# A change to a kernel

A Trainium2 kernel in raw Bass. Each change is traced through the code before it is run; then its result is given, and at the end why.

## The inputs

From the reference program:

~~~python
D_MODEL = 1024
BATCH = 1
SEQ = 256
DEPTH = 2
D_FF = 2816
CHUNK = 128
A_GROUPS = 8
A_GROUP_DIM = 128
A_WIDTH = A_GROUPS * A_GROUP_DIM
B_HEAD_DIM = 64
B_WIDTH = D_MODEL
B_HEADS = B_WIDTH // B_HEAD_DIM
DECAY_LORA = 64
AAA_LORA = 64
MV_LORA = 32
GATE_WIDTH = 2 * D_MODEL
SHIFT_WIDTH_FIRST = 3 * B_WIDTH + DECAY_LORA + AAA_LORA
SHIFT_WIDTH_REST = SHIFT_WIDTH_FIRST + MV_LORA
IN_WIDTH_FIRST = GATE_WIDTH + 2 * A_WIDTH + SHIFT_WIDTH_FIRST
IN_WIDTH_REST = GATE_WIDTH + 2 * A_WIDTH + SHIFT_WIDTH_REST
NORM_EPS = 1e-6
LN_EPS = 1e-5
GN_EPS = 64e-5
_first_inputs = first_inputs
_narrow_inputs = first_inputs
GRID_W = 64
CTX_LEN = 256
N_MIXERS = 3
HEAD_DIM = 64
ROPE_BASE = 10000.0
ROPE_PAIRS_PER_AXIS = HEAD_DIM // 4
Q_BLOCK = 128
NEG_INF = -1e30
DIFF_HEADS = D_MODEL // (2 * HEAD_DIM)
NA_HEADS = D_MODEL // HEAD_DIM
NA_KH_MAX = 8
NA_KW = 16
SWA_HEADS = D_MODEL // HEAD_DIM
SWA_KV_HEADS = SWA_HEADS // 4
SWA_WINDOW = 128
CONV_W = 3
def setup_inputs(seed=0):
    out = dict(first_inputs(seed))
    for name, value in second_inputs(seed + 1).items():
        if name != "x":
            out[name + "_2"] = value
    return out
def setup_inputs(seed=0):
    import zlib
    import numpy as np
    out = dict(_drawn_inputs(seed))
    spreads = {}
    factors = {'ada_b_2': 2.918,
     'norm_mix_2': 5.543,
     'ffn_conv_b_2': 7.887,
     'a_subln_2': 5.155,
     'b_rpb_2': 4.207}
    for name, (base, spread) in spreads.items():
        noise = np.random.default_rng([zlib.crc32(name.encode()), seed]).standard_normal(out[name].shape)
        drawn = base * np.exp(spread * noise) if base else spread * noise
        out[name] = __import__('jax').numpy.asarray(drawn.astype(out[name].dtype))
    for name, factor in factors.items():
        out[name] = (out[name] * factor).astype(out[name].dtype)
    return out
~~~

## The kernel

This version passes the check below. Parts that the changes do not touch are left out, as marked.

~~~python
from contextlib import ExitStack, contextmanager
import numpy as np
import concourse.bass as bass
from concourse import mybir
F32 = mybir.dt.float32
F32R = mybir.dt.float32r
ACT = mybir.ActivationFunctionType
ALU = mybir.AluOpType
AX = mybir.AxisListType
P = 128
D = 1024
T = 256
NT = T // P
KT = D // P
F = 2816
FT = F // P
LORA = 64
# ... lines 18 to 22 left out
UNIT = 2048
RAW, SPLIT = 2, 4
# ... lines 25 to 77 left out
G_ADA = G_BS + 16
G_SUB = G_ADA + 96
NCOL = G_SUB + 1
def stream_plan():
    plan, at = {}, 0
# ... lines 83 to 108 left out
    for j, (s, part, half) in enumerate(order):
# ... lines 110 to 116 left out
    def next(self, view, k=1):
        if self.i is None:
            self.base[view] = self.base.get(view, 0) + k
            return self.base[view]
        self.local[view] = self.local.get(view, 0) + k
        return self.i * self.per[view] + (self.base.get(view, 0) + self.local[view])
# ... lines 123 to 131 left out
def build(nc, wstream, wada, vecs, cols, consts, x_in, ctx_in, mus, lora, lort, wst, convw, cc, lam,
          toe, rope, window, out, mod_scr, vfirst_scr):
    ctx = ExitStack()
    with ctx:
# ... lines 136 to 148 left out
        w_hi = sb("w_hi", [P, SPLIT, UNIT], F32R)
        w_lo = sb("w_lo", [P, SPLIT, UNIT], F32R)
        ADW = sb("ADW", [P, ADA_SLOTS, UNIT], at=ring)
        X = sb("X", [P, NT, D])
        HA_hi, HA_lo = sb("HA_hi", [P, KT, T], F32R), sb("HA_lo", [P, KT, T], F32R)
        K_ = sb("K_", [P, NCONST])
        COL = sb("COL", [P, NCOL])
        SS = sb("SS", [P, 32])
        RS = sb("RS", [P, 32])
        ST = sb("ST", [P, 64])
# ... lines 159 to 174 left out
        HB_hi, HB_lo = ar("HB_hi", 78, [P, KT, T], F32R), ar("HB_lo", 86, [P, KT, T], F32R)
# ... lines 176 to 193 left out
        S, SG, ST_NEW = (ar(n, at, [P, 4, CHUNK]) for n, at in (("S", 50), ("SG", 52), ("ST_NEW", 53)))
# ... lines 195 to 199 left out
        QTX, QTC = ar("QTX", 8, [P, KT, T]), ar("QTC", 16, [P, KT, T])
# ... lines 201 to 204 left out
        SC = ar("SC", 0, [P, 2, 2, 512])
# ... lines 206 to 219 left out
        ACC = [ctx.enter_context(nc.psum_tensor(f"ACC{i}", [P, NT, 512], F32)) for i in range(2)]
# ... lines 221 to 228 left out
        names = ["land0", "land1", "ada_land0", "ada_land1", "ada_land2", "ada_land3",
# ... lines 230 to 242 left out
                 "o_ready", "o_copied", "o_free", "sc_free", "bias0", "bias1", "bias2", "bias_ready",
                 "bias_free", "win_land", "u_copy", "cv_ready", "cv_conv", "sg_ready", "hv_ready", "out_ready",
                 "out_land", "half_ready"]
        sem = {n: ctx.enter_context(nc.semaphore(n)) for n in names}
# ... lines 247 to 260 left out
        CHUNKS = (slice(0, CHUNK), slice(CHUNK, 2 * CHUNK))
        def side(ch, n):
            return CHUNKS[ch ^ n % 2]
        def place(n, at=0):
            return slice(at + CHUNK * (n // 2), at + CHUNK * (n // 2) + CHUNK)
        def four(t):
            return t.rearrange("p (n x) -> p n x", x=CHUNK)
# ... lines 268 to 281 stand in the diff
        def ident(n=P):
            return K_[0:n, C_ID:C_ID + n]
        def diag_of(s, first):
            return DIAG_X if first and s == 0 else DIAG
        def rates_of(s, first):
            return RB_X[:, :] if first and s == 0 else RB[:, s, :]
        @block.sync
        def _(eng):
# ... lines 290 to 293 left out
            def stream(a, b):
                for u in range(a, a + a % RAW):
                    eng.wait_ge(sem["lo_ready"], u + 1 - RAW)
                    eng.dma_start(raw[:, u % RAW, :], wstream[u]).then_inc(sem[f"land{u % RAW}"], 16)
                with eng.Fori((a + 1) // RAW, b // RAW) as i:
                    for s in range(RAW):
                        eng.wait_ge(sem["lo_ready"], i * RAW + (s + 1 - RAW))
                        eng.dma_start(raw[:, s, :], wstream[bass.ds(i * RAW + s, 1), :, :]
                                      .rearrange("a p n -> p (a n)")).then_inc(sem[f"land{s}"], 16)
                for u in range(b // RAW * RAW, b):
                    eng.wait_ge(sem["lo_ready"], u + 1 - RAW)
                    eng.dma_start(raw[:, u % RAW, :], wstream[u]).then_inc(sem[f"land{u % RAW}"], 16)
            def modulation(l):
                for n in range(ADA_UNITS):
                    if n < ADA_SLOTS:
                        eng.wait_ge(sem["unit_done"], PB_END[l] - SPLIT + n // 2 + 1)
# ... lines 310 to 324 left out
        def _(pe):
# ... lines 326 to 329 left out
            st = {"u": 0, "b": 0, "tp": 0, "at": 0}
            def mm(*a, **k):
                return pe.matmul(*a, skip_group_check=True, **k)
            def unit_wide(h_hi, h_lo, part, width=512, tiles=NT, mid=None):
                pe.wait_ge(sem["lo_ready"], c.next("lo_ready"))
                s, acc = st["u"] % SPLIT, ACC[st["b"] % 2]
                for k in range(4):
                    if k == 2 and part == 0 and mid:
                        mid()
                    cols_ = slice(512 * k, 512 * k + width)
                    for t in range(tiles):
                        a = h_hi[:, 4 * part + k, P * t:P * t + P]
                        al = h_lo[:, 4 * part + k, P * t:P * t + P]
                        mm(acc[:, t, 0:width], a, w_hi[:, s, cols_], start=part == 0 and k == 0, stop=False)
                        mm(acc[:, t, 0:width], a, w_lo[:, s, cols_], start=False, stop=False)
                        last = mm(acc[:, t, 0:width], al, w_hi[:, s, cols_], start=False, stop=part == 1 and k == 3)
                last.then_inc(sem["unit_done"], 1)
                st["u"] += 1
            def block_wide(h_hi, h_lo, fresh=False, between=None, **k):
                pe.wait_ge(sem[f"acc_free{st['b'] % 2}"], c.next(f"acc_free{st['b'] % 2}"))
                for part in range(2):
                    if part and between:
                        between()
# ... lines 353 to 358 stand in the diff
                acc = ACC[(st["b"] + n) % 2]
                cols_ = slice(1024 * k + 512 * n, 1024 * k + 512 * n + 512)
                for t in range(NT):
                    a, al = (z[:, 2 * j + k, P * t:P * t + P] for z in (FT_hi, FT_lo))
                    first, end = j == 0 and k == 0, j == FT // 2 - 1 and k == 1
                    mm(acc[:, t, :], a, w_hi[:, s, cols_], start=first, stop=False)
                    mm(acc[:, t, :], a, w_lo[:, s, cols_], start=False, stop=False)
                    last = mm(acc[:, t, :], al, w_hi[:, s, cols_], start=False, stop=end)
                return last
            def down(mid=None):
                for j in range(FT // 2 - 2):
                    pe.wait_ge(sem["feat_ready"], c.next("feat_ready"))
                    pe.wait_ge(sem["lo_ready"], c.next("lo_ready"))
                    for n in range(2):
                        if j == 0:
                            pe.wait_ge(sem[f"acc_free{(st['b'] + n) % 2}"], c.next(f"acc_free{(st['b'] + n) % 2}"))
                        for k in range(2):
                            last = down_part(j, k, n)
                    last.then_inc(sem["unit_done"], 1)
                    yield
                for j in (FT // 2 - 2, FT // 2 - 1):
                    pe.wait_ge(sem["feat_ready"], c.next("feat_ready"))
                    pe.wait_ge(sem["lo_ready"], c.next("lo_ready"))
# ... lines 382 to 384 left out
                for j in (FT // 2 - 2, FT // 2 - 1):
# ... lines 386 to 389 left out
                    last.then_inc(sem["unit_done"], 1)
                st["u"] += FT // 2
                st["b"] += 2
            def turn(src, n, dst=None, k0=0):
                pe.wait_ge(sem[f"tp_free{st['tp'] % 2}"], c.next(f"tp_free{st['tp'] % 2}"))
# ... lines 395 to 401 left out
            def features(src, wait):
# ... lines 403 to 430 left out
            def need_features(n=KT // 2):
                pe.wait_ge(sem["feat_ready"], c.next("feat_ready", n))
# ... lines 433 to 450 left out
            def mixer(l):
# ... lines 452 to 455 left out
                pe.wait_ge(sem[f"tp_free{st['tp'] % 2}"], c.next(f"tp_free{st['tp'] % 2}"))
# ... lines 457 to 468 left out
                def up(w, part):
                    for t in range(NT):
                        pe.wait_ge(sem[f"acc_free{st['b'] % 2}"], c.next(f"acc_free{st['b'] % 2}"))
# ... lines 472 to 476 left out
                def sums(t, tri):
                    if tri == C_TRIX:
                        pe.wait_ge(sem["sig_ready"], c.next("sig_ready"))
                    pe.wait_ge(sem[f"acc_free{st['b'] % 2}"], c.next(f"acc_free{st['b'] % 2}"))
# ... lines 481 to 517 left out
                for t in range(NT):
                    pe.wait_ge(sem[f"acc_free{st['b'] % 2}"], c.next(f"acc_free{st['b'] % 2}"))
# ... lines 520 to 696 left out
            def project(l):
                turned = turned_after(l)
                for j, (s, _, _) in enumerate(projections(l)):
                    if j == 6:
                        need_features()
                    block_wide(*((HB_hi, HB_lo) if s else (HA_hi, HA_lo)), fresh=j == 0,
                               between=first_scores if j + 1 == len(turned) else None)
                    if l and j == 0:
                        normed_features(XC, 1)
                    for _, _, (g, _) in turned[j]:
                        half_features(XN, "q_ready", g // 2)
                    if l == 0 and j in (1, 2):
                        normed_half(X, 0, j - 1, first=True)
            def pair_free(pair):
                pe.wait_ge(sem[f"acc_free{pair}"], c.next(f"acc_free{pair}", 0) + 1)
            def first_scores():
                for b in range(2):
                    pe.wait_ge(sem[f"tp_free{b}"], c.next(f"tp_free{b}", 0) + 1)
                st["z"] = (st["b"] + 1) % 2
                pair_free(st["z"])
                scores(0, 0, 0, 0)
            def scores(n, s, q, hp):
                keys = slice(T, 2 * T) if s else slice(0, 2 * T)
# ... lines 720 to 726 stand in the diff
                pe.wait_ge(sem["mix_ready"], c.next("mix_ready"))
                for hb in range(heads_):
                    pe.wait_ge(sem[f"tp_free{st['tp'] % 2}"], c.next(f"tp_free{st['tp'] % 2}"))
                    for k in range(nk):
                        last = pe.transpose(TP[st["tp"] % 2][:, P * k:P * k + P],
                                            (PRB if heads_ == 2 else PR)[:, n % 2, hb, P * k:P * k + P], ident())
                    last.then_inc(sem["tp_ready"], 1)
                    st["tp"] += 1
            def values(n, s, hp, heads_):
                nk, w = 2 if s else 4, P // heads_
                pe.wait_ge(sem["o_free"], c.next("o_free"))
                for hb in range(heads_):
                    pe.wait_ge(sem["at_ready"], c.next("at_ready"))
                    for k in range(nk):
                        kt = k if s == 0 else 2 + k
                        last = mm(M[n % 2][:, w * hb:w * hb + w], AT[:, st["at"] % 2, P * k:P * k + P],
                                  VV[:, kt, P * hp + w * hb:P * hp + w * hb + w], start=k == 0, stop=k == nk - 1)
                    st["at"] += 1
                last.then_inc(sem["o_ready"], 1)
            def head_feature(s, g):
                pe.wait_ge(sem["xn_ready"], c.next("xn_ready"))
                pe.wait_ge(sem[f"tp_free{st['tp'] % 2}"], c.next(f"tp_free{st['tp'] % 2}"))
                for k in range(2):
                    for t in range(NT):
                        last = pe.transpose(TP[st["tp"] % 2][:, (NT * k + t) * P:(NT * k + t + 1) * P],
# ... lines 752 to 760 stand in the diff
                scores(1, *PAIR_TURNS[1])
                scores(2, *PAIR_TURNS[2])
                for n in range(1, 33):
# ... lines 764 to 780 stand in the diff
                turns = [(0, q, hp) for q in range(NT) for hp in range(8)]
                turn_probs(0, 0, 2)
                pair_free(1 - st["z"])
                scores(1, *turns[1])
                scores(2, *turns[2])
# ... lines 786 to 792 left out
                need_features()
                c.next("x_half", 2)
                block_wide(HA_hi, HA_lo)
                block_wide(HA_hi, HA_lo, between=lambda: raw_half(0))
            def conv_ffn(l, s):
# ... lines 798 to 804 left out
                block_wide(HA_hi, HA_lo, fresh=True)
# ... lines 806 to 834 left out
        class Side:
# ... lines 836 to 840 left out
            def skip(self, units, blocks):
                self.pos += units
                self.b += blocks
# ... lines 844 to 846 left out
            def reached(self, units=2):
                self.pos += units
                return self.turn() + self.pos
            def pair(self):
                self.b += 1
                return ACC[(self.b - 1) % 2]
# ... lines 853 to 855 left out
            def acc_free(self):
                return sem[f"acc_free{(self.b - 1) % 2}"]
# ... lines 858 to 870 left out
        def _(act):
# ... lines 872 to 876 left out
            def split(n):
                for _ in range(min(n, NUNITS - e.u)):
                    (unit, land), s = arrival(e.u), e.u % SPLIT
                    act.wait_ge(sem[land], c.next(land, 16))
                    if e.u >= SPLIT:
                        act.wait_ge(sem["unit_done"], e.turn() + (e.u + 1 - SPLIT))
                    act.activation(w_hi[:, s, :], unit, ACT.Copy).then_inc(sem["hi_ready"], 1)
                    e.u += 1
# ... lines 885 to 937 left out
            def feature_hi(dst, gain=None):
# ... lines 939 to 942 left out
                else:
                    act.activation(dst, bank, ACT.Identity, scale=gain).then_inc(sem["hi_feat"], 1)
            def features_plain(hi, halves=(0, 1), gain=None):
                for h in halves:
                    for g in (2 * h, 2 * h + 1):
                        feature_hi(hi[:, 2 * g:2 * g + 2, :], gain)
            def swiglu(first=False, last=False):
# ... lines 950 to 952 left out
                def gate(b):
                    act.wait_ge(sem["unit_done"], e.reached())
# ... lines 955 to 977 left out
            def evacuate(dst, name, func=ACT.Identity, width=512, ahead=2):
                act.wait_ge(sem["unit_done"], e.reached())
# ... lines 980 to 983 left out
                act.drain().then_inc(e.acc_free(), 1)
# ... lines 985 to 990 left out
            def turned(n, p):
# ... lines 992 to 994 left out
            def wkv(l, n, between=None):
# ... lines 996 to 1022 left out
                for ch, rows in enumerate(CHUNKS):
                    act.wait_ge(sem["pp_ready"], c.next("pp_ready"))
                    act.activation(PM[rows, 0, :, :], four(M[0][rows, 0:256]), ACT.Copy).then_inc(sem["pm_even"], 1)
# ... lines 1026 to 1030 left out
            def mixer(l):
# ... lines 1032 to 1035 left out
                if l == 0:
                    act.wait_ge(sem["lam_ready"], c.next("lam_ready"))
                    act.activation(ST[:, 20:22], ST[:, 18:20], ACT.Exp).then_inc(sem["lam_exp"], 1)
# ... lines 1039 to 1052 left out
                for part in range(2):
                    rows = slice(LORA * part, LORA * part + LORA)
# ... lines 1055 to 1064 left out
                def sigmoid(dst, name):
                    for t in range(NT):
# ... lines 1067 to 1070 left out
                        act.drain().then_inc(e.acc_free(), 1)
# ... lines 1072 to 1075 left out
                if l:
                    act.wait_ge(sem["lo_ready"], PB_END[l])
# ... lines 1078 to 1080 left out
                def factors(*signs):
# ... lines 1082 to 1090 left out
                    act.drain().then_inc(e.acc_free(), 1)
# ... lines 1092 to 1116 left out
                features_plain(HA_hi, (0,))
                e.skip(2, 1)
                split(2)
                features_plain(HA_hi, (1,))
                for j in range(2):
                    e.skip(2, 1)
                    split(2)
                features_plain(HB_hi, (0,))
                e.skip(2, 1)
                split(2)
                features_plain(HB_hi, (1,))
                e.skip(2, 1)
                split(2)
                e.skip(2, 1)
            def project(l):
# ... lines 1132 to 1135 left out
                    for n in range(3):
                        load_bias(n)
                    modulated(l, 0, 1)
                turned = turned_after(l)
                for j, (s, part, half) in enumerate(projections(l)):
# ... lines 1141 to 1147 stand in the diff
                        act.activation(VV[:, 2 * s:2 * s + 2, 512 * half:512 * half + 512], acc[:, :, :], ACT.Copy)
                        act.drain().then_inc(e.acc_free(), 1)
                    elif s:
                        act.wait_ge(sem["unit_done"], e.reached())
                        acc = e.pair()
                        act.activation(cols(XN, half), acc[:, :, :], ACT.Copy)
                        act.drain().then_inc(e.acc_free(), 1)
                        act.drain().then_inc(sem["q_ready"], 1)
                    else:
# ... lines 1157 to 1164 stand in the diff
                for g in groups:
                    act.wait_ge(sem["tp_ready"], c.next("tp_ready"))
                    bank = e.bank()
                    dst = (QTC if s else QTX)[:, 2 * g:2 * g + 2, :] if part == Q_PART else \
                        KTT[:, 2 * g:2 * g + 2, T * s:T * s + T]
                    act.activation(dst, bank[:, :].rearrange("p (k n) -> p k n", n=T), ACT.Copy,
                                   scale=SCALE if part == Q_PART else 1.0)
                    act.drain().then_inc(e.tp_free(), 1)
            def load_bias(n):
                q, hp = n // 8, n % 8
                for r in range(2):
                    dy = 3 - (2 * q + r)
                    act.dma_start(BIAS[64 * r:64 * r + 64, n % 3, :, :],
                                  toe[hp, :, :, dy:dy + 4, :].rearrange("q h k c -> q h (k c)")) \
                        .then_inc(sem[f"bias{n % 3}"], 16)
            def turned_probs(n, nk, at):
                act.wait_ge(sem["tp_ready"], c.next("tp_ready"))
                bank = e.bank()
                act.activation(AT[:, at % 2, 0:nk * P], bank[:, 0:nk * P], ACT.Copy).then_inc(sem["at_ready"], 1)
                act.drain().then_inc(e.tp_free(), 1)
            def exps(n, nk, biased):
                st0 = 8 * (n % 2)
# ... lines 1187 to 1193 stand in the diff
                    if not biased:
                        act.drain().then_inc(sem["sc_free"], 1)
            def attend_pair():
                def outputs(n):
                    s, q, hp = PAIR_TURNS[n]
                    act.wait_ge(sem["o_copied"], c.next("o_copied"))
                    act.activation(OUTJ[:, :], head_out(s, q, hp)[:, 0, :], ACT.Square,
                                   accum_out=SS[:, turn_column(n):turn_column(n) + 1])
                    if n in (OWN_LAST, 31):
                        act.drain().then_inc(sem["ss_ready"], 1)
                keys = [2 if s else 4 for s, _, _ in PAIR_TURNS]
                turned_probs(0, 4, 0)
                exps(1, keys[1], False)
                for n in range(1, 33):
                    if n < 31:
                        exps(n + 1, keys[n + 1], False)
                    outputs(n - 1)
                    if n < 32:
                        turned_probs(n, keys[n], n)
                    if n == SCALE_AT:
# ... lines 1214 to 1227 stand in the diff
                split(2)
                modulated(0, 1, 0, (2, 3))
                e.skip(2, 1)
                split(2)
            def attend():
                def outputs(n):
                    q, hp = n // 8, n % 8
                    act.wait_ge(sem["o_ready"], c.next("o_ready"))
                    for hb in range(2):
                        k = 32 + 2 * (n % 4) + hb
                        act.activation(XN[:, q, P * hp + HD * hb:P * hp + HD * hb + HD], M[n % 2][:, HD * hb:HD * hb + HD],
                                       ACT.Identity, scale=ST[:, k:k + 1]).then_inc(sem["o_copied"], 1)
                    act.drain().then_inc(sem["o_free"], 1)
                for hb in range(2):
                    turned_probs(0, 4, hb)
# ... lines 1243 to 1260 left out
            def conv_ffn(l, s):
# ... lines 1262 to 1268 left out
                def up(b):
                    act.wait_ge(sem["unit_done"], e.reached())
                    acc = e.pair()
                    act.activation(US[:, b % 2, :, :], acc[:, :, :], ACT.Copy).then_inc(sem["u_copy"], 1)
                    act.drain().then_inc(e.acc_free(), 1)
# ... lines 1274 to 1330 left out
        def _(dve):
# ... lines 1332 to 1336 left out
            def split(n):
                for _ in range(min(n, NUNITS - e.u)):
                    (unit, _), s = arrival(e.u), e.u % SPLIT
                    dve.wait_ge(sem["hi_ready"], c.next("hi_ready"))
                    dve.tensor_tensor(w_lo[:, s, :], unit, w_hi[:, s, :].bitcast(F32),
                                      ALU.subtract).then_inc(sem["lo_ready"], 1)
                    e.u += 1
            tt, ts, stt = dve.tensor_tensor, dve.tensor_scalar, dve.scalar_tensor_tensor
            vec = {"n": 0}
            def vector():
                s = vec["n"] % 2
                vec["n"] += 1
                dve.wait_ge(sem[f"bc{s}"], c.next(f"bc{s}", 16))
                return BC[:, s, :]
# ... lines 1351 to 1364 left out
            def feature_lo(dst, dst_hi, gain=None):
# ... lines 1366 to 1370 left out
                else:
                    stt(dst, bank, gain, dst_hi.bitcast(F32), ALU.mult, ALU.subtract).then_inc(sem["feat_ready"], 1)
                dve.drain().then_inc(e.tp_free(), 1)
            def features_plain(hi, lo, halves=(0, 1), gain=None):
                for h in halves:
                    for g in (2 * h, 2 * h + 1):
                        feature_lo(lo[:, 2 * g:2 * g + 2, :], hi[:, 2 * g:2 * g + 2, :], gain)
# ... lines 1378 to 1413 left out
            def swiglu(gain, residual=None, last=False):
# ... lines 1415 to 1417 left out
                def hidden(b):
                    dve.wait_ge(sem["unit_done"], e.reached())
# ... lines 1420 to 1425 left out
                    dve.drain().then_inc(e.acc_free(), 1)
# ... lines 1427 to 1448 left out
            def ffn_residual(n):
# ... lines 1450 to 1452 left out
                else:
                    dve.wait_ge(sem["unit_done"], e.reached(0))
                acc = e.pair()
                stt(x, acc[:, :, :], 0.5, x, ALU.mult, ALU.add).then_inc(e.acc_free(), 1)
                dve.drain().then_inc(sem["x_half"], 1)
            def mixer_residual(n):
# ... lines 1459 to 1461 left out
                dve.wait_ge(sem["unit_done"], e.reached())
                acc = e.pair()
                tt(x, acc[:, :, :], x, ALU.add).then_inc(e.acc_free(), 1)
# ... lines 1465 to 1535 left out
            def mod_columns(l, group):
# ... lines 1537 to 1548 left out
                if group != 1:
                    w = group // 2
                    gain = (G_NMIX, G_NFFN)[w] + 8 * l
                    stt(MODS[:, l, w, :, :], MODC[:, l, 2 * w + 1, :, :], 1.0, per_head(COL[:, gain:gain + 8], KT, 2),
                        ALU.add, ALU.mult)
            def wkv(l, g, t):
# ... lines 1555 to 1587 left out
                for ch, rows in enumerate(CHUNKS):
# ... lines 1589 to 1601 left out
                    dve.tensor_copy(y[rows, 1:8:2, :], four(Y_[1][other, 0:256])).then_inc(sem["y_done"], 1)
# ... lines 1603 to 1633 left out
            def mixer(l):
# ... lines 1635 to 1690 left out
                for t in range(NT):
# ... lines 1692 to 1695 left out
                    dve.drain().then_inc(e.acc_free(), 1)
# ... lines 1697 to 1703 left out
                for j in range(2):
                    dve.wait_ge(sem["unit_done"], e.reached())
                    acc = e.pair()
                    tt(cols(MERG, j), acc[:, :, :], cols(GATE_B, j), ALU.mult).then_inc(e.acc_free(), 1)
# ... lines 1708 to 1710 left out
                for j in range(2):
                    dve.wait_ge(sem["unit_done"], e.reached())
                    acc = e.pair()
                    tt(cols(SQ, j), acc[:, :, :], cols(GATE_A, j), ALU.mult).then_inc(e.acc_free(), 1)
# ... lines 1715 to 1761 left out
            def modulated(l, w, s):
                row_rates(s)
                modulated_part(l, w, s, range(KT // 2))
            def rotate(acc, j):
                for t in range(NT):
                    src = acc[:, t, :]
                    x = XN[:, t, 512 * j:512 * j + 512]
                    h3 = "p (h x) -> p h x"
                    tt(x.rearrange(h3, x=HD), src.rearrange(h3, x=HD),
                       ROPE[:, 0, t, :].unsqueeze(1).broadcast_to([P, 8, HD]), ALU.mult)
                    for b in range(2):
                        v5 = "p (h a b i) -> p h a b i"
                        tt(QK[:, :].rearrange(v5, a=2, b=2, i=16)[:, :, :, b, :],
                           src.rearrange(v5, a=2, b=2, i=16)[:, :, :, 1 - b, :],
                           ROPE[:, 1, t, :].rearrange("p (a b i) -> p a b i", a=2, b=2)[:, :, b, :].unsqueeze(1)
                           .broadcast_to([P, 8, 2, 16]), ALU.mult)
                    dve.drain()
# ... lines 1779 to 1787 stand in the diff
                dve.wait_ge(sem["prob_ready"], c.next("prob_ready", 2))
                dve.reciprocal(ST[:, at:at + 2], ST[:, st0 + 4:st0 + 6])
                dve.drain()
                stt(ST[:, at + 1:at + 2], ST[:, at + 1:at + 2], ST[:, 16:17], ST[:, st0 + 4:st0 + 5],
                    ALU.mult, ALU.mult)
                dve.drain()
                p0, p1 = PR[:, n % 2, 0, 0:w], PR[:, n % 2, 1, 0:w]
                stt(p0, p1, ST[:, at + 1:at + 2], p0, ALU.mult, ALU.add)
                dve.drain().then_inc(sem["mix_ready"], 1)
            def biased_peak(n):
                st0 = 8 * (n % 2)
                for hb in range(2):
                    dve.wait_ge(sem["sc_ready"], c.next("sc_ready"))
                    src = ACC[(n + e.z) % 2][:, hb, :]
                    if hb == 0:
                        dve.wait_ge(sem["bias_ready"], c.next("bias_ready"))
                    tt(SC[:, n % 2, hb, 0:T], src[:, 0:T], BIAS[:, n % 3, hb, :], ALU.add)
                    dve.tensor_copy(SC[:, n % 2, hb, T:2 * T], src[:, T:2 * T])
                    dve.drain().then_inc(sem["sc_free"], 1)
                    if hb:
                        dve.drain().then_inc(sem["bias_free"], 1)
                    dve.tensor_reduce(ST[:, st0 + 2 + hb:st0 + 3 + hb], SC[:, n % 2, hb, :], AX.X, ALU.max,
                                      negate=True).then_inc(sem["max_ready"], 1)
            def biased_mix(n):
                st0, at = 8 * (n % 2), 32 + 2 * (n % 4)
                dve.wait_ge(sem["prob_ready"], c.next("prob_ready", 2))
                dve.reciprocal(ST[:, at:at + 2], ST[:, st0 + 4:st0 + 6])
                dve.drain().then_inc(sem["mix_ready"], 1)
            def project(l):
# ... lines 1817 to 1819 left out
                else:
                    modulated(l, 0, 1)
                turned = turned_after(l)
                for j, (s, part, half) in enumerate(projections(l)):
                    if j + 1 == len(turned):
# ... lines 1825 to 1831 stand in the diff
                        if part == K_PART:
                            dve.wait_ge(sem["tp_ready"], c.next("tp_ready", 0))
                        dve.wait_ge(sem["unit_done"], e.reached())
                        acc = e.pair()
                        if l == 0:
                            rotate(acc, half)
                        else:
                            dve.tensor_copy(cols(XN, half), acc[:, :, :])
# ... lines 1840 to 1847 stand in the diff
                def output(n):
                    (s, q, hp), k = PAIR_TURNS[n], 32 + 2 * (n % 4)
                    dve.wait_ge(sem["o_ready"], c.next("o_ready"))
                    ts(head_out(s, q, hp)[:, 0, :], M[n % 2][:, 0:P], ST[:, k:k + 1], None, ALU.mult) \
                        .then_inc(sem["o_copied"], 1)
# ... lines 1853 to 1856 left out
                def scaled_heads(s, groups=range(KT // 2)):
# ... lines 1858 to 1866 left out
                for n in range(1, 33):
# ... lines 1868 to 1871 left out
                    output(n - 1)
                    if n == ROOT_AT:
                        head_rates(0)
                    if n - SCALE_AT in (0, 1):
                        scaled_heads(0, (2 * (n - SCALE_AT), 2 * (n - SCALE_AT) + 1))
# ... lines 1877 to 1891 stand in the diff
                            split(2)
                        if (s, j) == (1, 0):
                            modulated_part(0, 1, 0, (2, 3))
                    dve.drain().then_inc(sem["bc_free"], 1)
                    dve.drain().then_inc(sem["norm_ready"], 1)
# ... lines 1897 to 1900 left out
            def attend():
# ... lines 1902 to 1909 left out
                features_plain(HA_hi, HA_lo)
                split(2)
                g = vector()
                for j in range(2):
                    dve.wait_ge(sem["unit_done"], e.reached())
                    gated(e.pair(), g, j, X)
# ... lines 1916 to 1920 left out
            def gated(acc, g, j, dst):
                tt(cols(XN, j), acc[:, :, :], g[:, 512 * j:512 * j + 512].unsqueeze(1).broadcast_to([P, NT, 512]),
                   ALU.mult).then_inc(e.acc_free(), 1)
                dve.drain()
                tt(cols(dst, j), cols(dst, j), cols(XN, j), ALU.add)
            def lam_sums():
# ... lines 1927 to 1929 left out
                dve.tensor_reduce(ST[:, 18:20], LAMB[:, 0:2, :], AX.X, ALU.add).then_inc(sem["lam_ready"], 1)
# ... lines 1931 to 1934 left out
            def conv_ffn(l, s, src):
# ... lines 1936 to 1988 left out
                for n in range(2):
                    if n == 0:
                        dve.wait_ge(sem["half_ready"], c.next("half_ready"))
                    else:
                        dve.wait_ge(sem["unit_done"], e.reached(0))
# ... lines 1994 to 2027 left out
            for t in range(NT):
                stt(XN[:, t, :], X[:, t, :], RS[:, t:t + 1], v, ALU.mult, ALU.mult).then_inc(sem["out_ready"], 1)
        @block.gpsimd
        def _(pool):
# ... lines 2032 to 2036 left out
            def vector(src):
                s = n_vec["n"] % 2
                n_vec["n"] += 1
                if n_vec["n"] > 2:
                    pool.wait_ge(sem["bc_free"], c.next("bc_free"))
                pool.dma_start(BC[:, s, :], src).then_inc(sem[f"bc{s}"], 16)
                return s, c.next(f"bc{s}", 16)
            def shifts(l):
                for n in range(7):
                    src, w, _ = shifted(l, n)
# ... lines 2047 to 2052 left out
                    pool.dma_start(dst[1:113], src[0:112]).then_inc(sem[f"shift{n % 2}"], 16)
                    pool.dma_start(dst[113:128], src[112:127]).then_inc(sem[f"shift{n % 2}"], 16)
                    pool.dma_start(dst[0:1, 1, :], src[127:128, 0, :]).then_inc(sem[f"shift{n % 2}"], 16)
            def mixer(l):
# ... lines 2057 to 2067 left out
                if l:
                    pool.wait_ge(sem["lo_ready"], PB_END[l])
# ... lines 2070 to 2094 left out
            def attend_pair():
                pool.wait_ge(sem["max_ready"], 1)
                for s in range(2):
                    vector(gate_row(0, 0, s))
                pool.wait_ge(sem["unit_done"], PLAN["up0"][0])
# ... lines 2100 to 2102 left out
                pool.wait_ge(sem["unit_done"], PLAN["qkv1"][0])
# ... lines 2104 to 2111 left out
            pool.dma_start(X[:, :, :], x_in.rearrange("a (t p) d -> p (a t) d", p=P)).then_inc(sem["x_land"], 16)
            pool.dma_start(K_[:, :], consts).then_inc(sem["const_land"], 16)
            pool.dma_start(COL[:, :], cols).then_inc(sem["const_land"], 16)
# ... lines 2115 to 2125 left out
            pool.wait_ge(sem["unit_done"], PLAN["wo1"][0])
# ... lines 2127 to 2173 left out
        for at, name in ((G_FFN1, "ffn1_norm"), (G_MIX, "mix_norm"), (G_FFN2, "ffn2_norm"), (G_NMIX, "norm_mix_2"),
                         (G_NFFN, "norm_ffn_2")):
# ... lines 2176 to 2216 left out
~~~

## The check

Each version is built for the chip and then run in the instruction-level simulator with its race detector on. The run must end, and the outputs must be finite and agree with the reference within bounds. A version can fail by a data race, a semaphore race, a deadlock, NaN or inf, wrong values, a read of memory that it has not written, or a refusal by the build. The simulator fills memory that was never written with NaN and refuses most reads of bytes that still belong to an earlier tile. The race detector takes semaphore waits and drains, with what follows from them, as order. Queue order serves between TensorE's matmuls and transposes, except in the row-tile case below; on another engine it does not order a compute instruction's write after an earlier compute instruction's read, whatever the distance. It also counts as data races, when nothing orders them, two engines on one PSUM bank and 32-partition quadrant, reads included; two matmuls from different row tiles of one tiling mode into one bank and quadrant; and two Pool instructions in which different Q7 cores both read or both write the same 16 partitions, the cores being counted from each operand's start partition. A wait on an engine's compute instruction covers its earlier compute instructions. Most reads of SBUF or PSUM bytes last written under another tensor's name are refused, padding included.

## Change 1, to the kernel above

~~~diff
--- before.py
+++ after.py
@@ -268,14 +268,20 @@
         def head(g, n):
             return slice(512 * g + HD * n, 512 * g + HD * n + HD)
         EACH = [[(s, q, hp) for q in range(NT) for hp in range(8)] for s in range(2)]
-        ORDER = [0, 0, 1, 0, 1] * 5 + [0] + [1] * 6
+        ORDER = [0, 0, 0, 1] * 5 + [0] + [1] * 11
         PAIR_TURNS = [EACH[s][ORDER[:n].count(s)] for n, s in enumerate(ORDER)]
-        OWN_LAST = 25
-        ROOT_AT, SCALE_AT, TURN_AT = OWN_LAST + 2, OWN_LAST + 3, OWN_LAST + 4
+        OWN_LAST = 20
+        LATE = OWN_LAST + 1
+        ROOT_AT, SCALE_AT, TURN_AT, FILL_AT = OWN_LAST + 2, OWN_LAST + 3, OWN_LAST + 4, OWN_LAST + 6
         def head_out(s, t, k, n=1):
             if s:
                 return QTC[:, k:k + n, P * t:P * t + P]
             return XN[:, t, P * k:P * k + n * P].rearrange("p (h n) -> p h n", n=P)
+        def score_area(n, s, z, w):
+            if s and n >= LATE:
+                at = T * ((n - LATE) % 2)
+                return ACC[1 - z][:, :, at:at + T]
+            return ACC[(n + z) % 2][:, :, 0:w]
         def turn_column(n):
             s, q, hp = PAIR_TURNS[n]
             return 16 * s + 8 * q + hp
@@ -353,6 +359,26 @@
                     if fresh:
                         need_features(2)
                     unit_wide(h_hi, h_lo, part, **k)
+                st["b"] += 1
+            def block_steps(h_hi, h_lo):
+                pe.wait_ge(sem[f"acc_free{st['b'] % 2}"], c.next(f"acc_free{st['b'] % 2}"))
+                acc = ACC[st["b"] % 2]
+                for part in range(2):
+                    need_features(2)
+                    pe.wait_ge(sem["lo_ready"], c.next("lo_ready"))
+                    s = st["u"] % SPLIT
+                    for k in range(4):
+                        cols_ = slice(512 * k, 512 * k + 512)
+                        for t in range(NT):
+                            a = h_hi[:, 4 * part + k, P * t:P * t + P]
+                            al = h_lo[:, 4 * part + k, P * t:P * t + P]
+                            mm(acc[:, t, :], a, w_hi[:, s, cols_], start=part == 0 and k == 0, stop=False)
+                            mm(acc[:, t, :], a, w_lo[:, s, cols_], start=False, stop=False)
+                            last = mm(acc[:, t, :], al, w_hi[:, s, cols_], start=False, stop=part == 1 and k == 3)
+                        if k == 3:
+                            last.then_inc(sem["unit_done"], 1)
+                        yield
+                    st["u"] += 1
                 st["b"] += 1
             def down_part(j, k, n):
                 s = (st["u"] + j) % SPLIT
@@ -720,7 +746,7 @@
                 for hb in range(2):
                     rows = slice(HD * hb, HD * hb + HD)
                     pe.wait_ge(sem["sc_free"], c.next("sc_free"))
-                    mm(ACC[(n + st["z"]) % 2][:, hb, 0:keys.stop - keys.start], (QTC if s else QTX)[rows, hp, P * q:P * q + P],
+                    mm(score_area(n, s, st["z"], keys.stop - keys.start)[:, hb, :], (QTC if s else QTX)[rows, hp, P * q:P * q + P],
                        KTT[rows, hp, keys], start=True, stop=True).then_inc(sem["sc_ready"], 1)
             def turn_probs(n, s, heads_):
                 nk = 2 if s else 4
@@ -752,9 +778,6 @@
                                             head_out(s, t, 2 * g + k)[:, 0, :], ident())
                 last.then_inc(sem["tp_ready"], 1)
                 st["tp"] += 1
-            def head_features(s):
-                for g in range(KT // 2):
-                    head_feature(s, g)
             def attend_pair():
                 turn_probs(0, 0, 1)
                 pair_free(1 - st["z"])
@@ -764,17 +787,22 @@
                     if n < 30:
                         scores(n + 2, *PAIR_TURNS[n + 2])
                     values(n - 1, PAIR_TURNS[n - 1][0], PAIR_TURNS[n - 1][2], 1)
+                    if n == FILL_AT:
+                        fill = block_steps(HA_hi, HA_lo)
+                        next(fill)
+                    if n >= FILL_AT:
+                        next(fill)
                     if n < 32:
                         turn_probs(n, PAIR_TURNS[n][0], 1)
                     if n - TURN_AT in (0, 1):
                         for g in (2 * (n - TURN_AT), 2 * (n - TURN_AT) + 1):
                             head_feature(0, g)
-                need_features()
-                block_wide(HA_hi, HA_lo)
-                head_features(1)
-                block_wide(HA_hi, HA_lo)
-                need_features()
-                block_wide(HB_hi, HB_lo)
+                for _ in fill:
+                    pass
+                block_wide(HA_hi, HA_lo, between=lambda: (head_feature(1, 0), head_feature(1, 1)))
+                head_feature(1, 2)
+                head_feature(1, 3)
+                block_wide(HB_hi, HB_lo, fresh=True)
                 normed_half(X, 0, 0)
                 block_wide(HB_hi, HB_lo, between=lambda: normed_half(X, 0, 1))
             def attend():
@@ -1141,7 +1169,7 @@
                     if j + 1 == len(turned):
                         e.z = (e.b + 1) % 2
                         exps(0, 4, l == 1)
-                        split(2)
+                        split(1)
                     if part == V_PART:
                         act.wait_ge(sem["unit_done"], e.reached())
                         acc = e.pair()
@@ -1157,8 +1185,8 @@
                         e.skip(2, 1)
                     for which in turned[j]:
                         take_turned(*which)
-                    if j + 2 < len(turned):
-                        split(2)
+                    if j + 1 < len(turned):
+                        split(2 if j + 2 < len(turned) else 1)
                     if l == 0 and j in (1, 2):
                         modulated(0, 0, 0, (0, 1) if j == 1 else (2, 3))
             def take_turned(s, part, groups):
@@ -1187,7 +1215,7 @@
                 for hb in range(2):
                     if biased or hb == 0:
                         act.wait_ge(sem["max_ready"], c.next("max_ready"))
-                    src = SC[:, n % 2, hb, :] if biased else ACC[(n + e.z) % 2][:, hb, 0:nk * P]
+                    src = SC[:, n % 2, hb, :] if biased else score_area(n, nk == 2, e.z, nk * P)[:, hb, :]
                     act.activation((PRB if biased else PR)[:, n % 2, hb, 0:nk * P], src, ACT.Exp,
                                    bias=ST[:, st0 + 2 + hb:st0 + 3 + hb], scale=1.0,
                                    accum_out=ST[:, st0 + 4 + hb:st0 + 5 + hb]).then_inc(sem["prob_ready"], 1)
@@ -1214,14 +1242,16 @@
                         root(16)
                     if n - TURN_AT in (0, 1):
                         features_plain(HA_hi, (n - TURN_AT,), gain=COL[:, G_SUB:G_SUB + 1])
+                    if n - FILL_AT in (1, 3):
+                        split(1)
                 c.next("o_ready", 32)
-                split(1)
+                e.skip(2, 1)
                 root(16, at=16)
-                split(1)
-                features_plain(HB_hi, gain=COL[:, G_SUB:G_SUB + 1])
-                for j in range(2):
-                    e.skip(2, 1)
-                    split(2)
+                for h in range(2):
+                    split(1)
+                    features_plain(HB_hi, (h,), gain=COL[:, G_SUB:G_SUB + 1])
+                e.skip(2, 1)
+                split(2)
                 row_squares(0)
                 modulated(0, 1, 0, (0, 1))
                 e.skip(2, 1)
@@ -1779,9 +1809,10 @@
                     tt(x, x, QK[:, :], ALU.add)
                     dve.drain()
             def pair_peak(n):
-                st0, w = 8 * (n % 2), T if PAIR_TURNS[n][0] else 2 * T
+                s = PAIR_TURNS[n][0]
+                st0, w = 8 * (n % 2), T if s else 2 * T
                 dve.wait_ge(sem["sc_ready"], c.next("sc_ready", 2))
-                dve.tensor_reduce(ST[:, st0 + 2:st0 + 4], ACC[(n + e.z) % 2][:, :, 0:w], AX.X, ALU.max, negate=True) \
+                dve.tensor_reduce(ST[:, st0 + 2:st0 + 4], score_area(n, s, e.z, w), AX.X, ALU.max, negate=True) \
                     .then_inc(sem["max_ready"], 1)
             def pair_mix(n):
                 st0, at, w = 8 * (n % 2), 32 + 2 * (n % 4), T if PAIR_TURNS[n][0] else 2 * T
@@ -1825,7 +1856,7 @@
                         e.z = (e.b + 1) % 2
                         (biased_peak if l else pair_peak)(0)
                         (biased_mix if l else pair_mix)(0)
-                        split(2)
+                        split(1)
                     if s or part == V_PART:
                         e.skip(2, 1)
                     else:
@@ -1840,8 +1871,8 @@
                         dve.drain().then_inc(e.acc_free(), 1)
                         dve.drain().then_inc(sem["q_ready"], 1)
                     e.skip_turns(2 * len(turned[j]))
-                    if j + 2 < len(turned):
-                        split(2)
+                    if j + 1 < len(turned):
+                        split(2 if j + 2 < len(turned) else 1)
                     if l == 0 and j in (1, 2):
                         modulated_part(0, 0, 0, (0, 1) if j == 1 else (2, 3))
             def attend_pair():
@@ -1877,15 +1908,21 @@
                     if n - TURN_AT in (0, 1):
                         e.skip_turns(TURN_AT + 1 if n == TURN_AT else 1)
                         features_plain(HA_hi, HA_lo, (n - TURN_AT,), gain=COL[:, G_SUB:G_SUB + 1])
+                    if n - FILL_AT in (1, 3):
+                        split(1)
                 e.skip_turns(31 - TURN_AT - 1)
                 head_rates(1)
-                split(2)
+                own = vector()
+                dve.wait_ge(sem["unit_done"], e.reached())
+                gated(e.pair(), own, 0, X)
                 scaled_heads(1)
                 c.next("o_copied", 32)
-                features_plain(HB_hi, HB_lo, gain=COL[:, G_SUB:G_SUB + 1])
+                for h in range(2):
+                    split(1)
+                    features_plain(HB_hi, HB_lo, (h,), gain=COL[:, G_SUB:G_SUB + 1])
                 for s, dst in ((0, X), (1, XC)):
-                    g = vector()
-                    for j in range(2):
+                    g = vector() if s else own
+                    for j in range(2) if s else (1,):
                         dve.wait_ge(sem["unit_done"], e.reached())
                         gated(e.pair(), g, j, dst)
                         if s == 0 or j == 0:
~~~

### Trace

1. The hunks, in order.
   - Tables: `ORDER` becomes `[0,0,0,1]*5+[0]+[1]*11`. `OWN_LAST` is 20, with new `LATE` and `FILL_AT`. `score_area` picks the PSUM columns of a turn's scores.
   - PE `block_steps`: a generator that runs one 512-wide block in 8 steps on `ACC[st["b"]%2]`, touching `acc_free`, `feat_ready`, `lo_ready` and `unit_done`.
   - PE `scores`: the output moves to `score_area`.
   - PE `attend_pair`: `head_features` is removed, the fill is placed at turns 26 to 32, and the tail is regrouped.
   - ACT `project`, `exps`, `attend_pair`: splits are regrouped and the read moves to `score_area`.
   - DVE `pair_peak`, `project`, `attend_pair`: the read moves, splits are regrouped, and `gated(..., own, 0, X)` comes early.

2. Tables. `[0,0,0,1]*5` has 20 entries, 15 zeros and 5 ones. Entry 20 is the 16th zero and entries 21 to 31 are ones, giving 16 ones and 32 turns. `OWN_LAST` = 20 is indeed the last s=0 turn. `LATE` = 21, `ROOT_AT` = 22, `SCALE_AT` = 23, `TURN_AT` = 24, `FILL_AT` = 26. The counts agree.

3. `score_area` by hand. `ACC[i]` is `[P, NT, 512]` F32, so 2048 bytes per index of dimension 1: two banks, one per `hb`.
   - Turn 19 (s=1, before `LATE`): `ACC[(19+z)%2]` = `ACC[1-z]`, columns 0:256.
   - Turn 20 (s=0): `ACC[z]`, columns 0:512.
   - Turn 21: `ACC[1-z]`, columns 0:256.
   - Turn 22: `ACC[1-z]`, columns 256:512.
   - Turn 23: `ACC[1-z]`, columns 0:256.
   - Turn 31: `ACC[1-z]`, columns 0:256.

   From turn 21 on, neighbouring turns no longer alternate tensors. They share the same two banks, on all 128 partitions, at disjoint columns. The shapes `[P, 2, 256]` suit both reader and writer.

4. Do the two halves meet on one bank from two engines? The writer is `mm(score_area(...)[:, hb, :], ...)` on PE, after `pe.wait_ge(sem["sc_free"], c.next("sc_free"))`, once per `hb`. The release is `act.drain().then_inc(sem["sc_free"], 1)` in `exps`, also once per `hb`.
   The PE order is `scores(0)`, `turn_probs(0)`, `scores(1)`, `scores(2)`, then in trip n `scores(n+2)`, `values(n-1)`, the fill, `turn_probs(n)`. The starting credit of `sc_free` is set in lines left out. The distance of two turns over two alternating pairs fits four credits, so that `scores(n+2)` waits for `exps(n)`, the previous user of that pair in the old layout.

5. Trip n=20 on that basis. PE issues `scores(22)` into `ACC[1-z]` columns 256:512 once `exps(20)` has released its halves. Turn 21 was written in trip 19 into columns 0:256 of the same banks.
   Its readers are `pair_peak(21)` on DVE, gated by `sc_ready` of turn 21, and `exps(21)` on ACT, gated by `max_ready`. ACT runs `exps(n + 1, ...)` at the head of trip n=20, exactly while PE is at `scores(22)`.

6. Could another wait on PE order turn 21's readers before `scores(22)`? Among the waits PE has passed are:
   - `mix_ready` in `turn_probs(19)`, whose `pair_mix(19)` needs only `prob_ready` of turn 19;
   - `at_ready` in `values(18)`, raised by `turned_probs(18)`, which ACT issues before `exps(20)`;
   - `tp_free` of an earlier turn.

   None reaches `exps(21)`. For DVE, `mix_ready` of turn 19 does not cover `pair_peak(21)`: DVE issues that peak in trip 20, after `pair_mix(19)` in trip 19. In the other direction, `scores(22)` has no edge to these reads, which wait only for turn 21's own increments.

7. Is a disjoint column range enough? The check counts two engines on one PSUM bank and 32-partition quadrant as a race, reads included. The Trainium skill's PSUM page says the same of the chip: a different address in the same bank and quadrant still collides. So the unordered pair is `mm` of turn 22 against `tensor_reduce` (or the `ACT.Exp` read) of turn 21, banks `hb` 0 and 1 of `ACC[1-z]`. It recurs for turns 23 to 31. Only a starting credit of two would close it, by making `scores(22)` wait for `exps(21)`. That would make the older alternation of pairs and the two-turn lead useless.

8. The fill's banks. `st["z"] = (st["b"]+1)%2` is set within the last project block, after which `st["b"]%2` equals z. `block_steps` therefore takes `ACC[z]`. Its last score user is turn 20, released by `exps(20)`, which PE has passed long before trip 26. The start flag of the fill clears only `ACC[z]` banks, and scores are single matmuls with `start=True, stop=True`. That place holds.

9. Fill steps. n=26 takes two, n=27 to 32 take six, and the closing `for _ in fill` ends the generator: 8 yields for 2 parts × 4 k. `need_features(2)` twice replaces the former 4. `HA` groups 0 to 3 come from the `head_feature(0, g)` calls in trips 24 and 25, before trip 26.

10. Splits. Project formerly made `split(2)` at the last block; now it makes one at j=len-2 and one at len-1, the same total. The two after the loop move to trips 27 and 29. ACT and DVE carry the same pattern. Those two reuse slots of project's last block, whose `unit_done` precedes the loop. The next two single splits need the fill's two units, which PE finishes without waiting for them. No cycle appears.

11. The tail. DVE's first `gated` awaits `unit_done` of the fill, writes `cols(XN, 0)` after the `head_feature(0, ...)` reads that this `unit_done` covers, and frees `ACC[z]`. `scaled_heads(1)` works on the context heads, which `head_out` places in `QTC`. The second block writes `ACC[1-z]` after `values(31)`, whose `at_ready` covers `exps(31)`. `fresh=True` takes 2 + 2 features for `HB`. `own` and the later `vector()` are the same two pool loads.

12. Weighing: the tail, the splits and the fill hold. The late score halves put a PE write and DVE/ACT reads on one bank, with nothing printed that orders them, and this is met at turn 22, before any output. The one reservation is the unprinted starting count of `sc_free`. The forecast is a data race by PSUM bank conflict.

Verdict before the run: it fails with a data race (chance of passing: 14 in 100).

### Result

The version failed with a data race.

~~~text
PsumBankConflict: PSUM bank conflict (core 0): DVE READ(ACC1) and the earlier PE WRITE(ACC1) both use PSUM bank 2, partitions 0-31, and nothing orders them: the earlier instruction is PE instruction #10190 and engine DVE is only synchronized with PE instructions through #10187.
Prior Instruction I-9955 :  PE Matmult wait:S[sc_free]>=45 out=[dt.float32@ACC1_set+256:[[1024, 128], [1, 256]]] in=[dt.float32@KTT_115_set+3328:[[4096, 64], [1, 256]], dt.float32@QTC_114_set+1536:[[2048, 64], [1, 128]]] start_tensor_calc=True stop_tensor_calc=True tile_size=(64, 128) tile_position=(0, 0)  update:S[sc_ready]++1
Current Instruction I-18515 : DVE TensorReduce wait:S[sc_ready]>=44 out=[dt.float32@ST_62_set+10:[[64, 128], [1, 2]]] in=[dt.float32@ACC1_set:[[1024, 128], [512, 2], [1, 256]]] op=AluOpType.max axis=AxisListType.X negate=True  update:S[max_ready]++1
~~~

## Trying a fix

Steps 6 and 7 found this. Turn 22, `hb` 0, is the prior PE write (`sc_free` >= 45, ACC1+256); turn 21's `pair_peak` is the current DVE read (`sc_ready` >= 44). Turns after `LATE` need two further releases, so each write follows the preceding turn's `exps`.

~~~diff
--- before.py
+++ after.py
@@ -746,5 +746,5 @@
                 for hb in range(2):
                     rows = slice(HD * hb, HD * hb + HD)
-                    pe.wait_ge(sem["sc_free"], c.next("sc_free"))
+                    pe.wait_ge(sem["sc_free"], c.next("sc_free") + (2 if s and n > LATE else 0))
                     mm(score_area(n, s, st["z"], keys.stop - keys.start)[:, hb, :], (QTC if s else QTX)[rows, hp, P * q:P * q + P],
                        KTT[rows, hp, keys], start=True, stop=True).then_inc(sem["sc_ready"], 1)
~~~

Turn 22 waits for 47 and 48, met by `exps(21)` if four credits start the count; `max_ready` puts its peak earlier too. Turn 31 ends at 66, reached by `exps(30)`. `exps(n + 1)` precedes everything in ACT trip n that needs PE's later work, so no cycle appears. The fill keeps `ACC[z]`. The risks are left-out DVE loop lines and a hidden second fault in the fill or tail. Chance of passing: 77 in 100.

The patched version passed the check.

The pass confirms that two further releases for turns 22 to 31 order each late write after the preceding turn's reads. It also bears out the four starting credits, which the try assumed: with three or fewer, turn 31's wait for 66 would need `exps(31)` and never end, and with five or more, turn 22's first matmul could pass its wait for 47 after `exps(20)` alone. The patch cures the fault, though it was not run on a chip. It gives up the two-turn lead there. `score_area` could instead give each late turn a whole bank, with both heads' matmuls ordered.

## Why change 1 failed

The rule that decides the case, in the check and the Trainium skill's PSUM page alike, goes by bank and quadrant, not by address. Before the change, `ACC[(n + z) % 2]` put neighbouring turns in different tensors, so waiting for the turn two back was enough.

A chip can be harmed: the PSUM page reports wrong reads and `PSUM_COLLISION` when such accesses overlap. This version's chip run: not run.

The trace in hindsight. The forecast was right. Step 7 decided it, on the columns worked out in step 3 and the missing order of steps 5 and 6.

Step 7's "Only a starting credit of two would close it" is too strong. The patched version leaves the starting credit alone and raises the waited count for the late turns, which closes the race while the earlier turns keep their lead.

Step 4 took four credits from unprinted lines, and step 12 kept that as a reservation. The failure rules out two, since that count would have made turn 22 wait for `exps(21)`; of all counts only four fits both runs. Step 6 also leaned on the partly unprinted DVE loop, and step 10 on the lookahead of unprinted splits. Steps 8 to 11 describe lines that the patched version keeps, and its pass shows no second fault there.

To carry over. When PSUM buffers are repacked so that successive turns use column halves of one bank, check that each PE write waits for the neighbouring turn's readers, not only for the last reader of its own columns. If two row tiles of one tiling mode come to share a bank and quadrant, check that their matmuls are ordered too.
